# A change to a kernel

A Trainium2 kernel in Tile for eight cores. Each change is traced through the code before it is run; then its result is given, and at the end why.

## The inputs

From the reference program:

~~~python
D_MODEL = 2048
BATCH = 1
SEQ = 512
DEPTH = 1
N_BRANCH = 4
BRANCH_WIDTH = D_MODEL // 4
LRU_WIDTH = BRANCH_WIDTH
LRU_BLOCKS = 8
LRU_BLOCK_DIM = LRU_WIDTH // LRU_BLOCKS
LRU_CONV = 4
LRU_C = 8.0
POOL_WIDTH = BRANCH_WIDTH
POOL_WINDOWS = (2, 4, 8, 16)
POOL_GROUPS = 4
POOL_GROUP_DIM = POOL_WIDTH // POOL_GROUPS
SCONV_WIDTH = BRANCH_WIDTH
SCONV_K = 3
ATTN_HEADS = 8
HEAD_DIM = BRANCH_WIDTH // ATTN_HEADS
ATTN_WIDTH = ATTN_HEADS * HEAD_DIM
Q_BLOCK = 128
D_FF = 4 * D_MODEL
EPS = 1e-6
IN_SIZES = (LRU_WIDTH, POOL_WIDTH, 3 * SCONV_WIDTH, 3 * ATTN_WIDTH, ATTN_HEADS, N_BRANCH * D_MODEL)
N_IN = sum(IN_SIZES)
kernel_name = "hybrid_gated_parallel_mixers"
_drawn_inputs = setup_float32
def setup_float32(seed: int = 0) -> dict:
    key = jax.random.key(0)
    ks = jax.random.split(key, 24)
    L, D, W = DEPTH, D_MODEL, BRANCH_WIDTH
    nrm = lambda k, shape, fan: jax.random.normal(k, shape, jnp.float32) * (fan ** -0.5)
    u = jax.random.uniform(ks[9], (L, LRU_WIDTH), jnp.float32, 0.9, 0.999)
    a0 = u ** (1.0 / LRU_C)
    return {
        "x": jax.random.normal(ks[0], (BATCH, SEQ, D), jnp.float32),
        "norm_mix_g": 1.0 + 0.1 * jax.random.normal(ks[1], (L, D), jnp.float32),
        "w_in": nrm(ks[2], (L, D, N_IN), D),
        "lru_conv_w": nrm(ks[3], (L, LRU_CONV, LRU_WIDTH), LRU_CONV),
        "lru_conv_b": 0.02 * jax.random.normal(ks[4], (L, LRU_WIDTH), jnp.float32),
        "lru_wr": nrm(ks[5], (L, LRU_BLOCKS, LRU_BLOCK_DIM, LRU_BLOCK_DIM), LRU_BLOCK_DIM),
        "lru_br": 0.02 * jax.random.normal(ks[6], (L, LRU_WIDTH), jnp.float32),
        "lru_wi": nrm(ks[7], (L, LRU_BLOCKS, LRU_BLOCK_DIM, LRU_BLOCK_DIM), LRU_BLOCK_DIM),
        "lru_bi": 0.02 * jax.random.normal(ks[8], (L, LRU_WIDTH), jnp.float32),
        "lru_lambda": jnp.log(a0) - jnp.log1p(-a0),
        "pool_w": nrm(ks[10], (L, POOL_GROUPS, POOL_GROUP_DIM, POOL_GROUP_DIM), POOL_GROUP_DIM),
        "pool_scale": 1.0 + 0.1 * jax.random.normal(ks[11], (L, POOL_WIDTH), jnp.float32),
        "sconv_w": nrm(ks[12], (L, SCONV_K, SCONV_WIDTH), SCONV_K),
        "q_norm_g": 1.0 + 0.1 * jax.random.normal(ks[13], (L, HEAD_DIM), jnp.float32),
        "k_norm_g": 1.0 + 0.1 * jax.random.normal(ks[14], (L, HEAD_DIM), jnp.float32),
        "forget_b": jax.random.uniform(ks[15], (L, ATTN_HEADS), jnp.float32, 1.0, 5.0),
        "w_branch": nrm(ks[16], (L, N_BRANCH, W, D), W),
        "w_out": nrm(ks[17], (L, D, D), D),
        "norm_mlp_g": 1.0 + 0.1 * jax.random.normal(ks[18], (L, D), jnp.float32),
        "w_mlp_up": nrm(ks[19], (L, D, D_FF), D),
        "w_mlp_down": nrm(ks[20], (L, D_FF, D), D_FF),
    }
def setup_float32(seed=0):
    import zlib
    import numpy as np
    out = dict(_drawn_inputs(seed))
    spreads = {}
    factors = {'lru_br': 45.046, 'lru_bi': 31.647, 'q_norm_g': 4.929, 'k_norm_g': 5.051}
    for name, (base, spread) in spreads.items():
        noise = np.random.default_rng([zlib.crc32(name.encode()), seed]).standard_normal(out[name].shape)
        drawn = base * np.exp(spread * noise) if base else spread * noise
        out[name] = __import__('jax').numpy.asarray(drawn.astype(out[name].dtype))
    for name, factor in factors.items():
        out[name] = (out[name] * factor).astype(out[name].dtype)
    return out
def setup_inputs():
    return {k: jnp.asarray(v).astype(jnp.bfloat16) for k, v in setup_float32(0).items()}
~~~

## The kernel

This version passes the check below.

~~~python
import contextlib
import numpy as np
import ml_dtypes
from concourse import mybir
import concourse.bass as bass
BF = mybir.dt.bfloat16
F32 = mybir.dt.float32
AF = mybir.ActivationFunctionType
OP = mybir.AluOpType
AX = mybir.AxisListType
AXS = ("core_a", "core_b", "hbm")
GROUPS = [list(range(8))]
PAT = "R p f -> S p R f"
EPS = 1e-6
def input_shard_spec():
    return {
        "x": (None, None, AXS),
        "norm_mix_g": (None, AXS),
        "norm_mlp_g": (None, AXS),
        "lru_conv_w": (None, None, AXS),
        "lru_conv_b": (None, AXS),
        "lru_br": (None, AXS),
        "lru_bi": (None, AXS),
        "lru_lambda": (None, AXS),
        "lru_wr": (None, AXS, None, None),
        "lru_wi": (None, AXS, None, None),
        "sconv_w": (None, None, AXS),
        "forget_b": (None, AXS),
        "w_branch": (None, None, None, AXS),
        "w_out": (None, None, AXS),
        "w_mlp_up": (None, None, AXS),
        "w_mlp_down": (None, None, AXS),
    }
def _consts():
    p = np.arange(128)[:, None]
    j = np.arange(128)[None, :]
    ident = (p == j).astype(np.float32)
    one = np.ones((128, 2), np.float32)
    mask = np.where(j > p, -1e30, 0.0).astype(np.float32)
    halves = np.zeros((128, 2), np.float32)
    halves[0:64, 0] = 1.0
    halves[64:128, 1] = 1.0
    cst = np.concatenate([mask, halves, one], 1).astype(ml_dtypes.bfloat16)
    bands = []
    for w in (2, 4, 8, 16):
        inside = (j - p >= 0) & (j - p < w)
        d = inside / w - ident
        d0 = inside / np.minimum(j + 1, w) - ident
        prev = ((j + 128 - p) < w) / w
        bands.append(np.concatenate([d0, prev, 0 * d, 0 * d, d, prev], 1))
    band = np.concatenate(bands, 0).astype(ml_dtypes.bfloat16)
    return ident.astype(ml_dtypes.bfloat16), cst, band
def kernel(tc, ins, outs):
    nc = tc.nc
    V, A, T, S, G = nc.vector, nc.scalar, nc.tensor, nc.sync, nc.gpsimd
    out = outs[0]
    w_in = ins["w_in"]
    id_np, cst_np, band_np = _consts()
    id_d = nc.inline_tensor(id_np, name="id_np")
    cst_d = nc.inline_tensor(cst_np, name="cst_np")
    hot_d = nc.inline_tensor(np.eye(8, dtype=np.float32).astype(ml_dtypes.bfloat16), name="hot_np")
    band_d = nc.inline_tensor(band_np, name="band_np")
    pid = S.partition_id()
    st = contextlib.ExitStack()
    with st:
        st.enter_context(tc.manual_schedule())
        P = st.enter_context(tc.tile_pool(name="P", bufs=1, side="left"))
        PS = st.enter_context(tc.tile_pool(name="PS", bufs=1, space=bass.MemoryType.PSUM))
        e1 = contextlib.ExitStack()
        E1 = e1.enter_context(tc.tile_pool(name="E1", bufs=1, side="right"))
        e2 = contextlib.ExitStack()
        E2 = e2.enter_context(tc.tile_pool(name="E2", bufs=1, side="left"))
        def mm(name):
            return PS.tile([128, 512], F32, name=name, tag="mm", bufs=4)
        def sm(name):
            return PS.tile([128, 512], F32, name=name, tag="sm", bufs=3)
        SLOT = {"gW0": 0, "wA": 1, "wB": 2, "gW1": 3, "gW2": 4, "gW3": 5,
                "upW0": 0, "upW1": 1, "upW2": 2, "upW3": 3, "dW0": 4, "dW1": 5}
        def ring(name):
            return P.tile([128, 4096], BF, name=name, tag=f"w8{SLOT[name]}", bufs=1)
        cst = P.tile([128, 132], BF, name="cst")
        idt = P.tile([128, 128], BF, name="idt")
        ident = idt[:, :]
        ones1 = cst[:, 130:131]
        maskt = cst[:, 0:128]
        halves = cst[:, 128:130]
        gmix = P.tile([128, 2], BF, name="gmix")
        gmixf = P.tile([128, 2], F32, name="gmixf")
        prm = P.tile([128, 16], BF, name="prm")
        pf = P.tile([128, 16], F32, name="pf")
        prm2 = P.tile([128, 4], BF, name="prm2")
        pf2 = P.tile([128, 4], F32, name="pf2")
        px = P.tile([128, 8], F32, name="px")
        xTo = P.tile([128, 2, 512], BF, name="xTo")
        st1 = P.tile([128, 4], F32, name="st1")
        st1a = P.tile([128, 8, 4], F32, name="st1a")
        rs1 = P.tile([128, 4], F32, name="rs1")
        st2 = P.tile([128, 4], F32, name="st2")
        st2a = P.tile([128, 8, 4], F32, name="st2a")
        rs2 = P.tile([128, 4], F32, name="rs2")
        brW = P.tile([128, 2, 8, 256], BF, name="brW")
        woW = P.tile([128, 16, 256], BF, name="woW")
        mg = P.tile([128, 2, 512], BF, name="mg")
        x1 = P.tile([128, 2, 512], BF, name="x1")
        x1g = P.tile([128, 2, 512], BF, name="x1g")
        x1a = P.tile([128, 2, 8, 512], BF, name="x1a")
        x1n = P.tile([128, 4, 256], BF, name="x1n")
        xTa = E1.tile([128, 2, 8, 512], BF, name="xTa")
        ya = E1.tile([128, 2, 8, 512], BF, name="ya")
        mga = E1.tile([128, 2, 8, 512], BF, name="mga")
        wgs = E1.tile([128, 4, 192], BF, name="wgs")
        psl = E1.tile([128, 4], BF, name="psl")
        pslf = E1.tile([128, 4], F32, name="pslf")
        fp = E1.tile([128, 32], F32, name="fp")
        fpa = E1.tile([128, 8, 32], F32, name="fpa")
        tg = E1.tile([128, 2, 4, 512], BF, name="tg")
        xn = E2.tile([128, 4, 256], BF, name="xn", tag="xn")
        xg = E2.tile([128, 2, 512], BF, name="xg", tag="xg")
        wz = E2.tile([128, 512], BF, name="wz")
        gWv = lambda t: t[:].rearrange("p (j r c) -> p j r c", j=2, r=8)
        gW = [gWv(ring("gW0"))]
        wA = ring("wA")[:].rearrange("p (i k c) -> p i k c", i=2, k=16)
        wB = ring("wB")[:].rearrange("p (i k c) -> p i k c", i=2, k=16)
        wT = [wB[:, 0], wA[:, 0], wA[:, 1]]
        wBx = wB[:, 1].rearrange("p k c -> p (k c)")
        wbp = wBx[:, 0:1024].rearrange("p (g c) -> p g c", g=4)
        wg = wBx[:, 1024:1536].rearrange("p (g c) -> p g c", g=4)
        gW += [gWv(ring(f"gW{b}")) for b in range(1, 4)]
        wV = E2.tile([128, 16, 128], BF, name="wV")
        band = E2.tile([128, 768], BF, name="band")
        wf = E2.tile([128, 2, 8], BF, name="wf")
        hot = E2.tile([128, 8], BF, name="hot")
        wrp = E2.tile([128, 128], BF, name="wrp")
        V.memset(prm[:], 0.0)
        V.memset(prm2[:], 0.0)
        V.memset(wz[:], 0.0)
        xv = ins["x"][0].rearrange("(t p) d -> p t d", p=128)
        S.dma_start(out=xn[:], in_=xv)
        A.dma_start(out=idt[:], in_=id_d[:, :])
        col = lambda ap: ap.rearrange("o c -> c o")
        A.dma_start(out=gmix[:], in_=ins["norm_mix_g"][0].rearrange("(j p) -> p j", p=128))
        def gcols(b, j):
            src = w_in[0, :, bass.ds(pid * 256 + (4104 + b * 2048), 256)].rearrange("(r j p) c -> p r j c", j=2, p=128)
            return src[:, :, j, :]
        def wcols(c0, n=64):
            return w_in[0, :, bass.ds(pid * 64 + c0, n)].rearrange("(k p) c -> p k c", p=128)
        S.dma_start(out=gW[0][:, 0], in_=gcols(0, 0))
        S.dma_start(out=wf[:], in_=w_in[0, bass.ds(pid * 256, 256), 4096:4104].rearrange("(j p) c -> p j c", p=128))
        c1 = contextlib.ExitStack()
        cc1 = c1.enter_context(tc.collective(
            replica_groups=GROUPS,
            shared_outs=[xTa[:], ya[:], st1a[:], fpa[:], mga[:], x1a[:]], sems=12))
        sem_i = [0]
        def send(cc, dst, src):
            i = sem_i[0]
            sem_i[0] += 1
            n = cc.remote_dma_broadcast_einops(dst, src, remote_sem=cc.sems[i], repeat=PAT)
            cc.wait_inc(cc.sems[i], n, acquire=[dst])
        G.memset(wrp[:], 0.0)
        scr = mm("scr0")
        def dummy(n):
            for _ in range(n):
                T.matmul(scr[:], wz[:, 0:128], wz[:], start=True, stop=True)
        dummy(5)
        V.tensor_copy(gmixf[:], gmix[:])
        tp = []
        for j in range(2):
            t_ = PS.tile([128, 512], BF, name=f"xtp{j}", tag="sm", bufs=3)
            tp.append(t_)
            for t in range(4):
                T.transpose(t_[:, t * 128:(t + 1) * 128], xn[:, t, j * 128:(j + 1) * 128], ident)
            hv = [slice(0, 256), slice(256, 512)]
            if j == 0:
                for h in hv:
                    V.tensor_scalar(xg[:, j, h], t_[:, h], gmixf[:, j:j + 1], None, OP.mult)
                    send(cc1, xTa[:, 0, :, h], xg[:, 0, h])
                V.memset(gW[0][0:1, 1, 0, 0:1], 0.0)
                V.memset(gW[0][0:1, 1, 4, 0:1], 0.0)
                sqj = E2.tile([128, 256], BF, name="sqj")
                for t in range(4):
                    A.activation(sqj[:], xn[:, t, :], AF.Square, accum_out=st1[:, t:t + 1])
                send(cc1, st1a[:], st1[:])
            else:
                for h in hv:
                    A.activation(xg[:, j, h], t_[:, h], AF.Copy, scale=gmixf[:, j:j + 1])
                    send(cc1, xTa[:, 1, :, h], xg[:, 1, h])
                A.copy(wT[1][0:1, 0, 0:1], gmixf[0:1, 0:1])
        dummy(4)
        psfp = sm("psfp")
        for t in range(4):
            for j in range(2):
                T.matmul(psfp[:, t * 8:t * 8 + 8], xg[:, j, t * 128:(t + 1) * 128], wf[:, j, :], start=j == 0, stop=j == 1)
        V.tensor_copy(fp[:], psfp[:, 0:32])
        send(cc1, fpa[:], fp[:])
        for j in range(2):
            V.tensor_copy(xTo[:, j, :], tp[j][:])
        for q in range(2):
            S.dma_start(out=gW[0][:, 1, q * 4:(q + 1) * 4], in_=gcols(0, 1)[:, q * 4:(q + 1) * 4])
        wA5 = wT[1].rearrange("p (r j) c -> p r j c", j=2)
        for j in range(2):
            for ci, c0 in enumerate((0, 1536)):
                src = w_in[0, :, bass.ds(pid * 64 + c0, 64)].rearrange("(r j p) c -> p r j c", j=2, p=128)
                S.dma_start(out=wA5[:, :, j, ci * 64:(ci + 1) * 64], in_=src[:, :, j, :])
        S.dma_start(out=wT[2][:, :, 0:64], in_=wcols(2048))
        S.dma_start(out=wT[2][:, :, 64:128], in_=wcols(1024))
        S.dma_start(out=wV[:, :, 0:64], in_=wcols(3584))
        S.dma_start(out=wV[:, :, 64:128], in_=wcols(512))
        S.dma_start(out=hot[:], in_=hot_d[bass.ds(pid, 1), :].to_broadcast([128, 8]))
        S.dma_start(out=cst[:], in_=cst_d[:, :])
        S.dma_start(out=wrp[0:64, 0:64], in_=ins["lru_wr"][0, 0])
        S.dma_start(out=wrp[0:64, 64:128], in_=ins["lru_wi"][0, 0])
        S.dma_start(out=wT[0][:, :, 0:64], in_=wcols(2560))
        S.dma_start(out=wT[0][:, :, 64:128], in_=wcols(3072))
        S.dma_start(out=band[:], in_=band_d[bass.ds((pid // 2) * 128, 128), :])
        G.dma_start(out=prm[:, 15:16], in_=ins["forget_b"][0:1, 0:1].to_broadcast([128, 1]))
        G.dma_start(out=prm[0:64, 11:12], in_=col(ins["lru_lambda"][0:1, :]))
        G.dma_start(out=prm[0:64, 4:8], in_=ins["lru_conv_w"][0].rearrange("k c -> c k"))
        G.dma_start(out=prm[64:128, 5:8], in_=ins["sconv_w"][0].rearrange("k c -> c k"))
        G.dma_start(out=prm[0:64, 8:9], in_=col(ins["lru_conv_b"][0:1, :]))
        G.dma_start(out=prm[0:64, 9:10], in_=col(ins["lru_br"][0:1, :]))
        G.dma_start(out=prm[64:128, 9:10], in_=col(ins["lru_bi"][0:1, :]))
        for b in range(1, 4):
            for j in range(2):
                S.dma_start(out=gW[b][:, j], in_=gcols(b, j))
        BL, BU = (0, 3), (2, 1)
        for p_ in range(2):
            S.dma_start(out=brW[0:64, p_], in_=ins["w_branch"][0, BL[p_]].rearrange("(r q) c -> q r c", q=64))
            if p_ == 0:
                S.dma_start(out=brW[64:128, p_], in_=ins["w_branch"][0, BU[p_]].rearrange("(r q) c -> q r c", q=64))
            else:
                S.dma_start(out=wg, in_=ins["pool_w"][0].rearrange("g i j -> i g j"))
                S.dma_start(out=wbp, in_=ins["w_branch"][0, 1].rearrange("(g p) c -> p g c", p=128))
        S.dma_start(out=woW[:], in_=ins["w_out"][0].rearrange("(k p) c -> p k c", p=128))
        KT = [(R, j) for j in range(2) for R in range(8)]
        def proj(i, name):
            ps = mm(name)
            for n, (R, j) in enumerate(KT):
                T.matmul(ps[:], wT[i][:, R * 2 + j, :], xTa[:, j, R, :], start=n == 0, stop=n == 15)
            return ps
        g0 = [[mm(f"g0{h}{c}") for c in range(2)] for h in range(2)]
        def gate0(j, h):
            for c, R in [(c, R) for q in range(0, 8, 4) for c in range(2) for R in range(q, q + 4)]:
                    T.matmul(g0[h][c][:, 0:256], gW[0][:, j, R, c * 128:(c + 1) * 128], xTa[:, j, R, h * 256:(h + 1) * 256],
                             start=j == 0 and R == 0, stop=j == 1 and R == 7)
        gate0(0, 0)
        gate0(0, 1)
        V.tensor_reduce(rs1[:], st1a[:].rearrange("p r t -> p t r"), AX.X, OP.add)
        V.tensor_scalar(rs1[:], rs1[:], 1.0 / 2048, EPS, OP.mult, OP.add)
        A.activation(rs1[:], rs1[:], AF.Sqrt)
        V.reciprocal(rs1[:], rs1[:])
        rb = E2.tile([128, 2, 4, 128], BF, name="rb")
        rhi = P.tile([128, 4], BF, name="rhi")
        rlo = P.tile([128, 4], BF, name="rlo")
        def spread(dst, hi, lo, src, n=4):
            V.tensor_copy(hi[:], src)
            V.tensor_tensor(lo[:], src, hi[:], OP.subtract)
            for h, s_ in enumerate((hi, lo)):
                V.tensor_copy(dst[:, h].rearrange("p a (b c) -> p (a b) c", b=n // 4),
                              s_[:].unsqueeze(2).to_broadcast([128, n, 512 // n]))
        def rows(ps, sp, parts=2):
            for t in range(4):
                for h in range(parts):
                    T.matmul(ps[:, t * 128:(t + 1) * 128], sp[:, h, t, :], ident, start=h == 0, stop=h == parts - 1)
        V.tensor_copy(rhi[:], rs1[:])
        V.tensor_copy(rb[:, 0], rhi[:].unsqueeze(2).to_broadcast([128, 4, 128]))
        vpad = E2.tile([128, 4, 128], BF, name="vpad")
        zpad = E2.tile([128, 4, 128], BF, name="zpad")
        kh = E2.tile([128, 512], BF, name="kh")
        CX = E2.tile([128, 516], BF, name="CX")
        pw = P.tile([128, 8], F32, name="pw")
        G.memset(vpad[:], 0.0)
        G.memset(zpad[:], 0.0)
        G.memset(wgs[:], 0.0)
        G.memset(kh[:], 0.0)
        qh = E2.tile([128, 512], BF, name="qh")
        G.memset(qh[64:128, :], 0.0)
        G.memset(qh[64:65, :], 1.0)
        G.memset(qh[96:97, :], 1.0)
        G.memset(CX[:], 0.0)
        V.memset(pw[:], -0.5)
        G.dma_start(out=prm2[0:64, 0:1], in_=col(ins["q_norm_g"][0:1, :]))
        G.dma_start(out=prm2[64:128, 0:1], in_=col(ins["k_norm_g"][0:1, :]))
        G.dma_start(out=prm2[:, 2:4], in_=ins["norm_mlp_g"][0].rearrange("(j p) -> p j", p=128))
        G.dma_start(out=psl[:], in_=ins["pool_scale"][0].rearrange("(g p) -> p g", p=128))
        gate0(1, 0)
        psr = sm("psr")
        rows(psr, rb, 1)
        rsb = E1.tile([128, 512], F32, name="rsb")
        A.copy(rsb[:], psr[:])
        gate0(1, 1)
        z0 = []
        for h in range(2):
            z = E1.tile([128, 512], F32, name=f"z0{h}", tag="zt", bufs=2)
            z0.append(z)
            for c in range(2):
                V.tensor_tensor(z[:, c * 256:(c + 1) * 256], g0[h][c][:, 0:256], rsb[:, h * 256:(h + 1) * 256], OP.mult)
        ps2 = proj(1, "psT2")
        gcx = E2.tile([128, 512], BF, name="gcx")
        xcx = E2.tile([128, 512], BF, name="xcx")
        gbx = E2.tile([128, 512], BF, name="gbx")
        up_ = slice(64, 128)
        lo = slice(0, 64)
        V.tensor_tensor(CX[lo, 3:515], ps2[lo, :], rsb[lo, :], OP.mult)
        V.tensor_tensor(gcx[up_, :], ps2[up_, :], rsb[up_, :], OP.mult)
        V.tensor_copy(pf[:], prm[:])
        V.tensor_scalar(px[:, 0:1], pf[:, 15:16], -1.0, None, OP.mult)
        A.activation(px[:, 1:2], pf[:, 11:12], AF.Softplus, scale=-1.0)
        V.tensor_scalar(px[:, 2:3], pf[:, 9:10], 0.5, None, OP.mult)
        V.tensor_scalar(px[:, 1:2], px[:, 1:2], -4.0, None, OP.mult)
        ps3 = proj(2, "psT3")
        V.tensor_tensor(xcx[up_, :], ps3[lo, :], rsb[lo, :], OP.mult)
        V.tensor_tensor(CX[up_, 3:515], gcx[up_, :], xcx[up_, :], OP.mult)
        V.tensor_tensor(gbx[up_, :], ps3[up_, :], rsb[up_, :], OP.mult)
        psv = mm("psV").rearrange("p (t c) -> p t c", t=4)
        for t in range(4):
            for n, (R, j) in enumerate(KT):
                T.matmul(psv[:, t, :], xTa[:, j, R, t * 128:(t + 1) * 128], wV[:, R * 2 + j, :],
                         start=n == 0, stop=n == 15)
        Pm = [E2.tile([128, (Q + 1) * 128], BF, name=f"Pm{Q}") for Q in range(4)]
        sst = E2.tile([128, 12], F32, name="sst")
        def att_s(Q):
            n = (Q + 1) * 128
            ps = (mm if Q == 3 else sm)(f"psS{Q}")
            d, qs = Q * 128, qh[:, Q * 128:n]
            T.matmul(ps[:, 0:n], qs, kh[:, 0:n], start=True, stop=True)
            V.tensor_tensor(ps[:, d:n], ps[:, d:n], maskt, OP.add)
            V.tensor_reduce(sst[:, Q:Q + 1], ps[:, 0:n], AX.X, OP.max, negate=True)
            A.activation(Pm[Q][:], ps[:, 0:n], AF.Exp, bias=sst[:, Q:Q + 1], accum_out=sst[:, 4 + Q:5 + Q])
        def att_n(Q):
            V.reciprocal(sst[:, 8 + Q:9 + Q], sst[:, 4 + Q:5 + Q])
            V.tensor_scalar(Pm[Q][:], Pm[Q][:], sst[:, 8 + Q:9 + Q], None, OP.mult)
        PTa = E2.tile([128, 4, 512], BF, name="PTa")
        def att_t(Q):
            n = (Q + 1) * 128
            pt = PS.tile([128, 512], BF, name=f"psPT{Q}", tag="sm", bufs=3)
            for K in range(Q + 1):
                T.transpose(pt[:, K * 128:(K + 1) * 128], Pm[Q][:, K * 128:(K + 1) * 128], ident)
            A.copy(PTa[:, 0:Q + 1, Q * 128:n], pt[:, 0:n].rearrange("p (k q) -> p k q", q=128))
        yy = PS.tile([128, 512], F32, name="yy", tag="yy", bufs=1)
        def att_v():
            for K in range(3, -1, -1):
                T.matmul(yy[:, K * 128:512], vpad[:, K, :], PTa[:, K, K * 128:512],
                         start=False, stop=K == 0, skip_group_check=K > 0)
        def fold():
            pt = PS.tile([128, 512], BF, name="pswg", tag="sm", bufs=3)
            for g in range(4):
                T.transpose(pt[:, g * 128:(g + 1) * 128], wg[:, g, :], ident)
            for g in range(4):
                A.activation(wgs[:, g, 64:192], pt[:, g * 128:(g + 1) * 128], AF.Copy, scale=pslf[:, g:g + 1])
        def fold2(g):
            pw_ = sm(f"psf{g}")
            for r in range(2):
                T.matmul(pw_[:, r * 256:(r + 1) * 256], wgs[:, g, r * 64:r * 64 + 128], wbp[:, g, :], start=True, stop=True)
            (V.tensor_copy if g % 2 else A.copy)(brW[64:128, 1, 2 * g:2 * g + 2, :].rearrange("p r c -> p (r c)"), pw_[64:128, :])
        def pool_b():
            for s in range(4):
                n = (512, 256, 256, 128)[s]
                o = 0 if s == 0 else 512
                T.matmul(yy[:, s * 128:s * 128 + n], zpad[:, s, :], band[:, o:o + n],
                         start=s == 0, stop=False, skip_group_check=s > 0)
        ym = E2.tile([128, 2, 512], BF, name="ym", tag="xg")
        U = E2.tile([128, 512], F32, name="U")
        Ub = E2.tile([128, 512], BF, name="Ub")
        def conv(part):
            if part == 0:
                V.tensor_scalar(U[:], CX[:, 3:515], pf[:, 7:8], pf[:, 8:9], OP.mult, OP.add)
            for k in ((0,), (1, 2))[part]:
                V.scalar_tensor_tensor(U[:], CX[:, k:k + 512], pf[:, 4 + k:5 + k], U[:], OP.mult, OP.add)
            if part == 1:
                V.tensor_copy(Ub[:], U[:])
        L = lambda n: E2.tile([128, 512], F32, name=n)
        tr, aa, th, gi, a2 = L("tr"), L("aa"), L("th"), L("gi"), L("a2")
        def lru_g():
            pr = sm("psr_")
            T.matmul(pr[:], wrp[:], Ub[:], start=True, stop=True)
            A.activation(tr[:], pr[:], AF.Tanh, scale=0.5, bias=px[:, 2:3])
            A.activation(aa[lo, :], tr[lo, :], AF.Exp, scale=px[lo, 1:2], bias=px[lo, 1:2])
            A.activation(th[lo, :], tr[lo, :], AF.Tanh, scale=px[lo, 1:2], bias=px[lo, 1:2])
        def lru_m():
            A.activation(a2[lo, :], aa[lo, :], AF.Square)
            V.scalar_tensor_tensor(th[lo, :], a2[lo, :], 1.0, th[lo, :], OP.add, OP.mult)
            A.activation(th[lo, :], th[lo, :], AF.Sqrt, scale=-0.25)
        def lru_s():
            V.tensor_tensor(gi[lo, :], gi[lo, :], th[lo, :], OP.mult)
            V.tensor_tensor_scan(ym[lo, 0, :], aa[lo, :], gi[lo, :], 0.0, OP.mult, OP.add)
            V.tensor_tensor(ym[up_, 0, :], U[up_, :], gbx[up_, :], OP.mult)
            send(cc1, ya[:, 0], ym[:, 0, :])
        def y1():
            A.copy(ym[:, 1, :], yy[:])
            send(cc1, ya[:, 1], ym[:, 1, :])
        gps = {}
        def gate(h, b, c, mid=None):
            if c == 0:
                gps[0] = mm(f"psg{h}{b}").rearrange("p (c t) -> p c t", c=2)
            ps = gps[0]
            for n, (R, j) in enumerate(KT):
                T.matmul(ps[:, c, :], gW[b][:, j, R, c * 128:(c + 1) * 128],
                         xTa[:, j, R, h * 256:(h + 1) * 256], start=n == 0, stop=n == 15)
                if n == 8 and mid is not None:
                    mid()
        zt = {}
        def gate_z(h, b, split=False):
            z = E1.tile([128, 2, 256], F32, name=f"zt{h}{b}", tag="zt", bufs=2)
            zt[0] = z
            V.tensor_tensor(z[:], gps[0], rsb[:, h * 256:(h + 1) * 256].unsqueeze(1).to_broadcast([128, 2, 256]), OP.mult)
            if not split:
                gate_a(h, b)
        def gate_a(h, b):
            A.activation(tg[:, h, b, :], zt[0][:].rearrange("p c t -> p (c t)"), AF.Tanh, scale=0.5)
        conv(0)
        fl = E2.tile([128, 4], F32, name="fl")
        fall = E2.tile([128, 32], F32, name="fall")
        V.tensor_reduce(fall[:], fpa[:].rearrange("p r f -> p f r"), AX.X, OP.add)
        nl = E2.tile([128, 4], F32, name="nl")
        V.tensor_tensor(fall[:].rearrange("p (t h) -> p t h", h=8), fall[:].rearrange("p (t h) -> p t h", h=8),
                        hot[:].unsqueeze(1).to_broadcast([128, 4, 8]), OP.mult)
        V.tensor_reduce(fl[:], fall[:].rearrange("p (t h) -> p t h", h=8), AX.X, OP.add)
        V.tensor_tensor(fl[:], fl[:], rs1[:], OP.mult)
        A.activation(nl[:], fl[:], AF.Softplus, scale=-1.0, bias=px[:, 0:1])
        for t in range(4):
            A.activation(vpad[:, t, 0:64], psv[:, t, 0:64], AF.Copy, scale=rs1[:, t:t + 1])
            A.activation(zpad[:, t, 64:128], psv[:, t, 64:128], AF.Copy, scale=rs1[:, t:t + 1])
        for h in range(2):
            A.activation(tg[:, h, 0, :], z0[h][:], AF.Tanh, scale=0.5)
        conv(1)
        nlb = E2.tile([128, 2, 4, 128], BF, name="nlb", tag="xn")
        nhi = P.tile([128, 4], BF, name="nhi")
        nlo = P.tile([128, 4], BF, name="nlo")
        spread(nlb, nhi, nlo, nl[:])
        V.tensor_copy(pf2[:], prm2[:])
        V.tensor_copy(pslf[:], psl[:])
        V.tensor_copy(px[:, 4:5], pf2[:, 0:1])
        V.tensor_scalar(px[lo, 4:5], pf2[lo, 0:1], 0.125, None, OP.mult)
        ps1 = proj(0, "psT1")
        T1e = E2.tile([128, 512], BF, name="T1e")
        sqq = E2.tile([128, 512], BF, name="sqq")
        V.tensor_tensor(T1e[:], ps1[:], rsb[:], OP.mult)
        V.tensor_tensor(sqq[:], T1e[:], T1e[:], OP.mult)
        cum = E2.tile([128, 512], F32, name="cum")
        r64, r96 = slice(64, 65), slice(96, 97)
        psc = sm("psc")
        rows(psc, nlb)
        psn = sm("psn")
        def norms():
            for t in range(4):
                T.matmul(psn[:, t * 2:t * 2 + 2], sqq[:, t * 128:(t + 1) * 128], halves, start=True, stop=True)
            lru_g()
        gate(0, 1, 0, norms)
        rqk = E2.tile([128, 8], F32, name="rqk")
        V.tensor_scalar(rqk[:], psn[:, 0:8], 1.0 / 64, EPS, OP.mult, OP.add)
        G.tensor_tensor(rqk[:], rqk[:], pw[:], OP.pow)
        rqb = rb
        qhi = P.tile([128, 8], BF, name="qhi")
        qlo = P.tile([128, 8], BF, name="qlo")
        V.tensor_tensor_scan(cum[r64, :], qh[r64, :], psc[r64, :], 0.0, OP.mult, OP.add)
        G.tensor_copy(kh[r64, :], cum[r64, :])
        G.tensor_tensor(kh[r96, :], cum[r64, :], kh[r64, :], OP.subtract)
        V.scalar_tensor_tensor(gi[lo, :], tr[up_, :], 1.0, U[lo, :], OP.add, OP.mult)
        spread(rqb, qhi, qlo, rqk[:], 8)
        lru_m()
        gate(0, 1, 1)
        psx = sm("psx")
        rows(psx, rqb)
        V.scalar_tensor_tensor(qh[lo, :], T1e[lo, :], px[lo, 4:5], psx[lo, :], OP.mult, OP.mult)
        V.scalar_tensor_tensor(kh[lo, :], T1e[up_, :], px[up_, 4:5], psx[up_, :], OP.mult, OP.mult)
        gate_z(0, 1)
        gate(0, 2, 0)
        att_s(0)
        att_s(1)
        att_n(0)
        att_s(2)
        att_n(1)
        att_s(3)
        att_n(2)
        gate(0, 2, 1)
        att_n(3)
        pool_b()
        att_t(0)
        att_t(1)
        gate_z(0, 2, split=True)
        lru_s()
        gate(0, 3, 0)
        att_t(2)
        att_t(3)
        gate_a(0, 2)
        gate(0, 3, 1)
        gate_z(0, 3)
        att_v()
        y1()
        upW = [ring(f"upW{u}") for u in range(4)]
        A.copy(upW[1][0:1, 0:1], pf[0:1, 0:1])
        e2.close()
        M = st.enter_context(tc.tile_pool(name="M", bufs=1, side="left"))
        def load_up(u):
            S.dma_start(out=upW[u][:].rearrange("p (k c) -> p k c", c=256),
                        in_=ins["w_mlp_up"][0, :, u * 256:(u + 1) * 256].rearrange("(k p) c -> p k c", p=128))
        for u in range(2):
            load_up(u)
        W = P.tile([128, 2, 512], BF, name="Wp")
        def branch(h):
            m = []
            for p_ in range(2):
                pl = mm(f"pl{h}{p_}")
                pu = mm(f"pu{h}{p_}")
                for c in range(2):
                    for R in range(8):
                        T.matmul(pl[:, c * 256:(c + 1) * 256], brW[0:64, p_, R, c * 128:(c + 1) * 128],
                                 ya[0:64, p_, R, h * 256:(h + 1) * 256], start=R == 0, stop=R == 7)
                        T.matmul(pu[:, c * 256:(c + 1) * 256], brW[64:128, p_, R, c * 128:(c + 1) * 128],
                                 ya[64:128, p_, R, h * 256:(h + 1) * 256], start=R == 0, stop=R == 7)
                a, b = W[:, 0, :], W[:, 1, :]
                dst = mg[:, h, :]
                if p_ == 0:
                    V.scalar_tensor_tensor(dst, tg[:, h, BL[p_], :], 1.0, pl[:], OP.add, OP.mult)
                else:
                    V.scalar_tensor_tensor(b, tg[:, h, BL[p_], :], 1.0, pl[:], OP.add, OP.mult)
                    V.tensor_tensor(dst, dst, b, OP.add)
                V.scalar_tensor_tensor(a, tg[:, h, BU[p_], :], 1.0, pu[:], OP.add, OP.mult)
                V.tensor_tensor(dst, dst, a, OP.add)
            send(cc1, mga[:, h], mg[:, h, :])
        def wout(h):
            ps = mm(f"pw{h}").rearrange("p (c t) -> p c t", c=2)
            for ct in range(2):
                for n, (R, j) in enumerate(KT):
                    T.matmul(ps[:, ct, :], woW[:, R * 2 + j, ct * 128:(ct + 1) * 128],
                             mga[:, h, R, j * 256:(j + 1) * 256], start=n == 0, stop=n == 15)
            hs = slice(h * 256, (h + 1) * 256)
            V.scalar_tensor_tensor(x1[:, :, hs], ps, 0.5, xTo[:, :, hs], OP.mult, OP.add)
            for ct in range(2):
                V.tensor_scalar(x1g[:, h, ct * 256:(ct + 1) * 256], x1[:, ct, hs], pf2[:, 2 + ct:3 + ct], None, OP.mult)
            send(cc1, x1a[:, h], x1g[:, h, :])
        def wout_stat(h):
            for t in range(2):
                tt = h * 2 + t
                xp = PS.tile([128, 256], BF, name=f"xp{tt}", tag="sm", bufs=3)
                for ct in range(2):
                    T.transpose(xp[:, ct * 128:(ct + 1) * 128], x1[:, ct, tt * 128:(tt + 1) * 128], ident)
                A.activation(mg[:, 0, 0:256], xp[:], AF.Square, accum_out=st2[:, tt:tt + 1])
                A.copy(x1n[:, tt, :], xp[:])
        fold()
        gate(1, 1, 0)
        for g in range(4):
            fold2(g)
        A.copy(upW[2][0:1, 0:1], pf[0:1, 0:1])
        load_up(2)
        gate(1, 1, 1)
        gate_z(1, 1)
        branch(0)
        gate(1, 2, 0)
        gate(1, 2, 1)
        gate_z(1, 2)
        gate(1, 3, 0)
        V.tensor_copy(upW[3][0:1, 0:1], pf[0:1, 0:1])
        wout(0)
        load_up(3)
        gate(1, 3, 1)
        gate_z(1, 3)
        branch(1)
        wout_stat(0)
        late = {}
        def up(h, u):
            ps = mm(f"pup{h}{u}").rearrange("p (c t) -> p c t", c=2)
            for i in range(2):
                f = u * 2 + i
                for n, (R, j) in enumerate(KT):
                    T.matmul(ps[:, i, :], upW[u][:, (R * 2 + j) * 256 + i * 128:(R * 2 + j) * 256 + (i + 1) * 128],
                             x1a[:, h, R, j * 256:(j + 1) * 256], start=n == 0, stop=n == 15)
            rl = P.tile([128, 512], BF, name=f"rl{h}{u}", tag="rl", bufs=2)
            A.activation(rl[:], ps.rearrange("p c t -> p (c t)"), AF.Relu)
            o = late["hown"][:, h, u // 2, (u % 2) * 512:(u % 2 + 1) * 512]
            V.tensor_tensor(o, rl[:], rl[:], OP.mult)
        hown = M.tile([128, 2, 2, 1024], BF, name="hown")
        oo = M.tile([128, 4, 256], BF, name="oo")
        late["hown"] = hown
        up(0, 0)
        up(0, 1)
        wout(1)
        c1.close()
        e1.close()
        LT = st.enter_context(tc.tile_pool(name="LT", bufs=1, side="right"))
        ha = LT.tile([128, 2, 2, 8, 1024], BF, name="ha")
        og = LT.tile([128, 4, 8, 256], BF, name="og")
        dW = [(ring if q < 2 else lambda n: LT.tile([128, 4096], BF, name=n))(f"dW{q}")[:].rearrange("p (k c) -> p k c", c=256)
              for q in range(4)]
        cc2 = st.enter_context(tc.collective(
            replica_groups=GROUPS, shared_outs=[ha[:], og[:], st2a[:]], sems=11, stream="late"))
        sem_i[0] = 0
        send(cc2, ha[:, 0, 0], hown[:, 0, 0, :])
        for q in range(4):
            S.dma_start(out=dW[q], in_=ins["w_mlp_down"][0, q * 2048:(q + 1) * 2048, :].rearrange("(k p) c -> p k c", p=128))
        up(0, 2)
        wout_stat(1)
        send(cc2, st2a[:], st2[:])
        up(0, 3)
        send(cc2, ha[:, 0, 1], hown[:, 0, 1, :])
        V.tensor_reduce(rs2[:], st2a[:].rearrange("p r t -> p t r"), AX.X, OP.add)
        V.tensor_scalar(rs2[:], rs2[:], 1.0 / 2048, EPS, OP.mult, OP.add)
        V.reciprocal(rs2[:], rs2[:])
        up(1, 0)
        up(1, 1)
        send(cc2, ha[:, 1, 0], hown[:, 1, 0, :])
        up(1, 2)
        up(1, 3)
        send(cc2, ha[:, 1, 1], hown[:, 1, 1, :])
        for t in range(4):
            h, tt = t // 2, t % 2
            ps = mm(f"pd{t}")
            held = None
            cuts = (0, 128, 192, 256) if t == 3 else (0, 256)
            for c in range(len(cuts) - 1):
                cs = slice(cuts[c], cuts[c + 1])
                pc = ps[:, cs] if c == 0 else mm(f"pd3{c}")[:, cs]
                n = 0
                for ch in range(2):
                    for R in range(8):
                        for i in range(4):
                            T.matmul(pc, ha[:, h, ch, R, i * 256 + tt * 128:i * 256 + (tt + 1) * 128],
                                     dW[R // 2][:, R % 2 * 8 + ch * 4 + i, cs], start=n == 0, stop=n == 63)
                            n += 1
                if t == 3:
                    fin = V.scalar_tensor_tensor(oo[:, t, cs], pc, rs2[:, t:t + 1], x1n[:, t, cs], OP.mult, OP.add)
                    send(cc2, og[:, t, :, cs], oo[:, t, cs])
                    if held is not None:
                        held_st = S.dma_start(out=held[0], in_=held[1])
                        tc.add_manual_dep(held_st.ins, fin.ins.name, mybir.DependencyInfo(
                            mybir.DependencyClass.Sync, mybir.DependencyReason.DATA), reason="behind the last exchange")
                        held = None
                    ov = out[0, t * 128:(t + 1) * 128, :].rearrange("p (r c) -> p r c", r=8)[:, :, cs]
                    if c == 1:
                        held = (ov, og[:, t, :, cs])
                    else:
                        S.dma_start(out=ov, in_=og[:, t, :, cs])
            if t == 3:
                continue
            V.scalar_tensor_tensor(oo[:, t, :], ps[:, 0:256], rs2[:, t:t + 1], x1n[:, t, :], OP.mult, OP.add)
            send(cc2, og[:, t], oo[:, t, :])
            S.dma_start(out=out[0, t * 128:(t + 1) * 128, :], in_=og[:, t].rearrange("p r c -> p (r c)"))
~~~

## The check

Each version is built for the chip and then run in the instruction-level simulator with its race detector on. The run must end, and the outputs must be finite and agree with the reference within bounds. A version can fail by a data race, a semaphore race, a deadlock, NaN or inf, wrong values, a read of memory that it has not written, or a refusal by the build. The simulator fills memory that was never written with NaN and refuses most reads of bytes that still belong to an earlier tile. Tile gives a tile its slot at its first write; tiles of one tag take their slots in the order in which the code first writes them, while other ready work may be reordered; a deadlock over slots is found when the kernel is built. The race detector takes semaphore waits and drains, with what follows from them, as order. Queue order serves between TensorE's matmuls and transposes, except in the row-tile case below; on another engine it does not order a compute instruction's write after an earlier compute instruction's read, whatever the distance. It also counts as data races, when nothing orders them, two engines on one PSUM bank and 32-partition quadrant, reads included; two matmuls from different row tiles of one tiling mode into one bank and quadrant; and two Pool instructions in which different Q7 cores both read or both write the same 16 partitions, the cores being counted from each operand's start partition. A wait on an engine's compute instruction covers its earlier compute instructions. Most reads of SBUF or PSUM bytes last written under another tensor's name are refused, padding included.

## Change 1, to the kernel above

~~~diff
--- before.py
+++ after.py
@@ -135,17 +135,17 @@
         V.memset(prm2[:], 0.0)
         V.memset(wz[:], 0.0)
         xv = ins["x"][0].rearrange("(t p) d -> p t d", p=128)
-        S.dma_start(out=xn[:], in_=xv)
+        A.dma_start(out=xn[:, 0:2], in_=xv[:, 0:2])
         A.dma_start(out=idt[:], in_=id_d[:, :])
+        A.dma_start(out=xn[:, 2:4], in_=xv[:, 2:4])
         col = lambda ap: ap.rearrange("o c -> c o")
-        A.dma_start(out=gmix[:], in_=ins["norm_mix_g"][0].rearrange("(j p) -> p j", p=128))
+        G.dma_start(out=gmix[:], in_=ins["norm_mix_g"][0].rearrange("(j p) -> p j", p=128))
         def gcols(b, j):
             src = w_in[0, :, bass.ds(pid * 256 + (4104 + b * 2048), 256)].rearrange("(r j p) c -> p r j c", j=2, p=128)
             return src[:, :, j, :]
         def wcols(c0, n=64):
             return w_in[0, :, bass.ds(pid * 64 + c0, n)].rearrange("(k p) c -> p k c", p=128)
         S.dma_start(out=gW[0][:, 0], in_=gcols(0, 0))
-        S.dma_start(out=wf[:], in_=w_in[0, bass.ds(pid * 256, 256), 4096:4104].rearrange("(j p) c -> p j c", p=128))
         c1 = contextlib.ExitStack()
         cc1 = c1.enter_context(tc.collective(
             replica_groups=GROUPS,
@@ -184,7 +184,6 @@
                 for h in hv:
                     A.activation(xg[:, j, h], t_[:, h], AF.Copy, scale=gmixf[:, j:j + 1])
                     send(cc1, xTa[:, 1, :, h], xg[:, 1, h])
-                A.copy(wT[1][0:1, 0, 0:1], gmixf[0:1, 0:1])
         dummy(4)
         psfp = sm("psfp")
         for t in range(4):
@@ -194,6 +193,8 @@
         send(cc1, fpa[:], fp[:])
         for j in range(2):
             V.tensor_copy(xTo[:, j, :], tp[j][:])
+        V.tensor_copy(wT[1][0:1, 0, 0:1], gmixf[0:1, 0:1])
+        S.dma_start(out=wf[:], in_=w_in[0, bass.ds(pid * 256, 256), 4096:4104].rearrange("(j p) c -> p j c", p=128))
         for q in range(2):
             S.dma_start(out=gW[0][:, 1, q * 4:(q + 1) * 4], in_=gcols(0, 1)[:, q * 4:(q + 1) * 4])
         wA5 = wT[1].rearrange("p (r j) c -> p r j c", j=2)
@@ -238,8 +239,10 @@
                 T.matmul(ps[:], wT[i][:, R * 2 + j, :], xTa[:, j, R, :], start=n == 0, stop=n == 15)
             return ps
         g0 = [[mm(f"g0{h}{c}") for c in range(2)] for h in range(2)]
-        def gate0(j, h):
+        def gate0(j, h, mid=None):
             for c, R in [(c, R) for q in range(0, 8, 4) for c in range(2) for R in range(q, q + 4)]:
+                    if mid is not None and c == 0 and R == 4:
+                        mid()
                     T.matmul(g0[h][c][:, 0:256], gW[0][:, j, R, c * 128:(c + 1) * 128], xTa[:, j, R, h * 256:(h + 1) * 256],
                              start=j == 0 and R == 0, stop=j == 1 and R == 7)
         gate0(0, 0)
@@ -282,9 +285,8 @@
         G.dma_start(out=prm2[64:128, 0:1], in_=col(ins["k_norm_g"][0:1, :]))
         G.dma_start(out=prm2[:, 2:4], in_=ins["norm_mlp_g"][0].rearrange("(j p) -> p j", p=128))
         G.dma_start(out=psl[:], in_=ins["pool_scale"][0].rearrange("(g p) -> p g", p=128))
-        gate0(1, 0)
         psr = sm("psr")
-        rows(psr, rb, 1)
+        gate0(1, 0, lambda: rows(psr, rb, 1))
         rsb = E1.tile([128, 512], F32, name="rsb")
         A.copy(rsb[:], psr[:])
         gate0(1, 1)
@@ -539,12 +541,14 @@
                 A.copy(x1n[:, tt, :], xp[:])
         fold()
         gate(1, 1, 0)
-        for g in range(4):
-            fold2(g)
+        fold2(0)
+        fold2(1)
+        gate(1, 1, 1)
+        fold2(2)
+        fold2(3)
+        gate_z(1, 1)
         A.copy(upW[2][0:1, 0:1], pf[0:1, 0:1])
         load_up(2)
-        gate(1, 1, 1)
-        gate_z(1, 1)
         branch(0)
         gate(1, 2, 0)
         gate(1, 2, 1)
~~~

### Trace

1. Hunks, in order.
 - Loads: `xn` (E2, [128,4,256] BF) now arrives in two A-queue DMAs, `xn[:, 0:2]` and `xn[:, 2:4]`, with `idt` between. `gmix` moves from A to G. The S load of `wf` (E2, [128,2,8]) is removed here.
 - The A copy into `wT[1][0:1, 0, 0:1]` (tile `wA`, tag w81) is removed from the j == 1 branch.
 - After `send(cc1, fpa[:], fp[:])` and the two `xTo` copies, a V copy into the same `wT[1]` element is added, then the S load of `wf`.
 - `gate0` gains `mid`, called at c == 0 and R == 4.
 - `rows(psr, rb, 1)` becomes that `mid` inside `gate0(1, 0)`; `psr` is tag sm.
 - `fold2(0..3)` is split around `gate(1, 1, 1)`; `gate_z(1, 1)` and the `upW[2]` copy and load follow.

2. Split of `xn`. `xv` has shape [128, 4, 256]; slices 0:2 and 2:4 give [128, 2, 256] on both sides, and their union is the whole tile. First reader: `T.transpose(t_[:, t * 128:...], xn[:, t, ...], ident)`, t = 0..3. Trips 0 and 1 need the first DMA and trips 2 and 3 the second. The Square activations read `xn[:, t, :]` likewise. Is an order between two DMAs on one queue relied upon? No: each reader gets its own dependency on its writer from the tile tracking, and the two destinations are disjoint. This closes on the slices.

3. `gmix` on G. Source and destination are both BF, so nothing casts, and either DGE could do it. The only reader is `V.tensor_copy(gmixf[:], gmix[:])`, later in the code, a tracked read after write. The next `G.` line in the code is `G.memset(wrp[:], 0.0)` on other bytes. Nothing is left open there.

4. The `wf` load. Question: is it still written before its first read? Writers of `wf` in the whole printed kernel: one, the S DMA. There is no memset of it; `V.memset` covers `prm`, `prm2`, `wz`, `gW[0]` corners and `pw`, and the G memsets cover `wrp`, `vpad`, `zpad`, `wgs`, `kh`, `qh`, `CX`. Readers: `T.matmul(psfp[:, t * 8:t * 8 + 8], xg[:, j, t * 128:(t + 1) * 128], wf[:, j, :], ...)`.

5. Line order after the change, from the hunk contexts: `dummy(4)`, `psfp = sm("psfp")`, the t/j loop of matmuls, `V.tensor_copy(fp[:], psfp[:, 0:32])`, `send(cc1, fpa[:], fp[:])`, the `xTo` copies, the new V copy, and only then `S.dma_start(out=wf[:], ...)`. Trip t=0, j=0 reads `wf[:, 0, :]`, 8 columns on 128 partitions; t=0, j=1 reads `wf[:, 1, :]`; through t=3, j=1, eight matmuls read it. All eight precede the only write in program order.

6. Could the scheduler place the DMA first? Dependencies are derived from the access order: a later write over a tile read earlier is a write after read, so the DMA is made to follow the matmuls, not the reverse. Queue parallelism between S and T does not help, since that edge holds the DMA. The DMA that would have supplied the 8 forget columns lands after `psfp` is consumed, and nothing reads `wf` again.

7. What do the matmuls see? `wf` is a tile of its own name in E2 with no earlier write. It gets its slot at the first write, which is now later than the read. Those bytes were never written under `wf`, and its slot has no earlier occupant, so they are NaN fill. If the run went on, NaN would pass through `fp`, `fpa`, `fall`, `nl`, `cum` and `kh` into attention. The unwritten read itself is met earlier than any such output.

8. `wT[1]` copy on V. It reads `gmixf`, written by V at the start, and writes one element of `wA`. The following S loads of `wA5` overwrite it; their write after write is tracked. `wA` is first written here rather than on A, with tag w81 and no earlier occupant. Sound.

9. `gate0` with `mid`. Pair order: q=0 gives c0 R0-3, c1 R0-3; q=4 gives c0 R4-7, c1 R4-7. `c == 0 and R == 4` fires once, at the ninth pair. `rows` then does t=0..3 into `psr`, `start` and `stop` both true. Does that clear an open `g0` group? The PSUM page of the Trainium skill says `first_mm` clears bits only in its own 2 KiB bank, and each [128,512] F32 tile fills one bank, so `g0[0][0]` and `psr` are apart. Slot: the sm order is xtp0, xtp1, psfp, psr with bufs=3, so psr takes one that an earlier of these tiles has left; their last readers, the `fp` and `xTo` copies on V, are well before. `rb[:, 0]` is written before the call, and `A.copy(rsb[:], psr[:])` follows it.

10. `fold2` split. It reads `wbp`, part of tile `wB` (w82), and `wgs`; `upW[2]` shares w82, and its first write `A.copy(upW[2][0:1, 0:1], ...)` still follows `fold2(3)`. `psf2` and `psf3` are sm tiles, while `psg11` is an mm tile and stays readable until `gate_z(1, 1)`, before `branch(0)` asks for more mm tiles. `brW[64:128, 1]` is complete before `branch(0)` reads it. No fault there.

11. Weighing: the moved `wf` load sits behind its only readers, a fault on every schedule, and it comes earliest. The other hunks closed. The forecast is a read of never-written memory at the `psfp` matmuls; should that read be let through, NaN would be the second-best description.

Verdict before the run: it reads memory that it has not written, or goes out of bounds (chance of passing: 3 in 100).

### Result

The version read memory that it had not written, or went out of bounds.

~~~text
concourse.bass_interp.WorkerFailure: Worker process crashed during simulation: 1 (exit code 1), 2 (exit code 1), 3 (exit code 1), 4 (exit code 1), 5 (exit code 1), 7 (exit code 1), 8 (exit code 1)
Worker 1 raised RuntimeError: Attempt to read data for sbuf tensor wf_153 (id: 49) accessed memory that's uninitialized
(The other workers' errors are in this exception's `raised`, and on stderr.)
~~~

## Trying a fix

Steps 4 to 7 of the trace found this: the message's `wf_153` is `wf`, read by the eight `psfp` matmuls ahead of its only write. The repair must put that load before them, still behind the collective's opening, where change 1 wants it late.

~~~diff
--- before.py
+++ after.py
@@ -186,4 +186,5 @@
                     send(cc1, xTa[:, 1, :, h], xg[:, 1, h])
         dummy(4)
+        S.dma_start(out=wf[:], in_=w_in[0, bass.ds(pid * 256, 256), 4096:4104].rearrange("(j p) c -> p j c", p=128))
         psfp = sm("psfp")
         for t in range(4):
@@ -195,5 +196,4 @@
             V.tensor_copy(xTo[:, j, :], tp[j][:])
         V.tensor_copy(wT[1][0:1, 0, 0:1], gmixf[0:1, 0:1])
-        S.dma_start(out=wf[:], in_=w_in[0, bass.ds(pid * 256, 256), 4096:4104].rearrange("(j p) c -> p j c", p=128))
         for q in range(2):
             S.dma_start(out=gW[0][:, 1, q * 4:(q + 1) * 4], in_=gcols(0, 1)[:, q * 4:(q + 1) * 4])
~~~

All of `wf` is now written before the eight matmuls, so each gets a tracked read after write. The load waits on nothing computed from `psfp`, so no cycle arises on S, and its tile has a slot of its own. The loads of `gW[0]` and `wA` still follow. What remains is a second fault behind the first in the `mid` call or the `fold2` split; their slots and PSUM banks hold up when counted, so a pass is likely. Chance of passing: 92 in 100.

The patched version passed the check.

The run confirms that loading `wf` ahead of the `psfp` matmuls cures the fault; the patched version was not run on a chip. It gives up only the load's late place behind the `xTo` copies. The matmuls, with the `fp` copy and its send, could instead move behind the load. In the forecast, "The loads of `gW[0]` and `wA` still follow" is too wide: `S.dma_start(out=gW[0][:, 0], in_=gcols(0, 0))` precedes it. No run tested the other hunks alone.

## Why change 1 failed

The deciding rule is the check's: most reads of memory never written fail, a matmul's read of its operand among them. Dependencies follow program order, so a write traced after a read cannot feed it. In the original kernel the `wf` load stood just after the `gW[0][:, 0]` load, ahead of every reader.

A chip would be harmed too (not run): the product would use leftover SBUF bytes, and `fp`, `fpa`, `fall` and `nl` would follow from them.

The trace in hindsight. The deciding steps are 4 and 5, which hold: one writer, and every reader ahead of it. Step 6 closed the question of scheduling by the write-after-read edge, and the failed read bears that out. The trace named no second fault, and the pass showed none. The hunks that it closed in steps 2, 3, 8, 9 and 10 all remain in the patched version; they passed together with the mended load.

To carry over. When a change moves a load later in the code, list every reader of that tile that needs the loaded bytes and check that each still stands after the load, above all when the load is the tile's only writer.
